# A change to a kernel

A Trainium2 kernel in Tile. Each change is traced through the code before it is run; then its result is given, and at the end why.

## The inputs

From the reference program:

~~~python
D_MODEL = 1024
BATCH = 1
SEQ = 512
DEPTH = 1
DEC_BATCH = 8
DEC_SEQ = 8
PAST_LEN = 4096
PAGE_SIZE = 128
N_HEADS = 8
QK_NOPE = 64
QK_ROPE = 32
QK_HEAD = QK_NOPE + QK_ROPE
V_HEAD = 64
Q_LORA = 384
KV_LORA = 256
ROPE_THETA = 10000.0
ATTN_SCALE = QK_HEAD ** -0.5
Q_BLOCK = 128
CONV_DIM = 512
CONV_WIDTH = 3
D_FF = int(math.ceil(8 * D_MODEL / 3 / 256)) * 256
ALPHA = (2.0 * DEPTH) ** 0.25
BETA = (8.0 * DEPTH) ** -0.25
LN_EPS = 1e-5
RMS_EPS = 1e-6
SPLITS = [Q_LORA, Q_LORA + KV_LORA, Q_LORA + KV_LORA + QK_ROPE, Q_LORA + KV_LORA + QK_ROPE + 3 * CONV_DIM]
N_IN = SPLITS[-1] + 2 * D_MODEL
kernel_name = 'hybrid_mla_shortconv_adaln_deepnorm_step'
_first_inputs = setup_inputs
_narrow_inputs = setup_inputs
~~~

The reference program's inputs, by name, type and shape:

~~~text
x_prompt: float32 [1, 512, 1024]
x_sample: float32 [8, 8, 1024]
cache_kv_latent: float32 [1, 320, 128, 256]
cache_k_rope: float32 [1, 320, 128, 32]
state_conv: float32 [1, 8, 2, 512]
page_table: int32 [8, 32]
c_prompt: float32 [1, 1024]
c_sample: float32 [8, 1024]
w_ada: float32 [1, 1024, 6144]
b_ada: float32 [1, 6144]
w_in: float32 [1, 1024, 4256]
q_norm_g: float32 [1, 384]
kv_norm_g: float32 [1, 256]
w_uq: float32 [1, 384, 768]
w_ukv: float32 [1, 256, 8, 128]
w_oa: float32 [1, 512, 1024]
conv_w: float32 [1, 3, 512]
w_oc: float32 [1, 512, 1024]
w_o: float32 [1, 1024, 1024]
ln1_g: float32 [1, 1024]
ln1_b: float32 [1, 1024]
w_ff1: float32 [1, 1024, 2816]
w_ff3: float32 [1, 1024, 2816]
w_ff2: float32 [1, 2816, 1024]
ln2_g: float32 [1, 1024]
ln2_b: float32 [1, 1024]
~~~

## The kernel

This version passes the check below. Parts that the changes do not touch are left out, as marked.

~~~python
import itertools
import numpy as np
import concourse.bass as bass
from concourse import mybir
F32 = mybir.dt.float32
F32R = mybir.dt.float32r
I32 = mybir.dt.int32
AF = mybir.ActivationFunctionType
ALU = mybir.AluOpType
AX = mybir.AxisListType
PSUM = bass.MemoryType.PSUM
D = 1024
SEQ = 512
NB = 8
NT = 8
NS = NB * NT
T = SEQ + NS
HT = T // 2
PB = SEQ - HT
HEADS = 8
QL = 384
KVL = 256
CD = 512
DFF = 2816
KFF = DFF // 128
PAST = 4096
PAGE = 128
NPAGES = PAST // PAGE
GP = 4
NG = NPAGES // GP
NRAW, AHEAD, NG2, PF, P3 = 7, 2, 8, 2, 0
GK = GP * PAGE
ALPHA = 2.0 ** 0.25
SCALE = 96.0 ** -0.5
LN_EPS = 1e-5
RMS_EPS = 1e-6
NEG = -1e30
MULT, ADD, SUB, MAX = ALU.mult, ALU.add, ALU.subtract, ALU.max
V_BADA, V_QG, V_KVG, V_CW, V_L1G, V_L1B, V_L2G, V_L2B, NV = 0, 48, 51, 53, 65, 73, 81, 89, 97
def build(tc, a):
# ... lines 41 to 43 left out
    dma = nc.sync.dma_start
    v = nc.vector
    g = nc.gpsimd
    def act(out, in_, func=AF.Copy, **kw):
        nc.scalar.activation(out=out, in_=in_, func=func, **kw)
    def tt(out, in0, in1, op, eng=None):
        return (eng or v).tensor_tensor(out=out, in0=in0, in1=in1, op=op)
    def split(src, hi, lo, eng=None):
        act(hi, src)
        tt(lo, src, hi.bitcast(F32), SUB, eng)
    pools = []
    def pool(name, **kw):
        p = tc.tile_pool(name=name, bufs=1, reuse_waits="tile", **kw)
        t = p.__enter__()
        pools.append((p, t))
        return t
    def close(t):
        p, u = pools.pop([x[1] for x in pools].index(t))
        p.__exit__(None, None, None)
    psp = pool("psp", space=PSUM)
    def ps_acc():
        return psp.tile([128, 512], F32, tag="acc", bufs=3, name="acc")
    def ps_sc():
        return psp.tile([128, 512], F32, tag="sc", bufs=3, name="sc")
    def ps_pv():
        return psp.tile([128, 512], F32, tag="pv", bufs=2, name="pv")
    base = pool("base")
    ident = base.tile([128, 128], F32, name="ident")
    ones = base.tile([128, 128], F32, name="ones")
    vec = base.tile([128, NV], F32, name="vec")
    ada = base.tile([128, 6, 8, 9], F32, name="ada")
    wp = [pool("w", side="right"), 3, 512, 3]
    def wload(src, n=1024, hl=None, tag="", to=None, eng=None):
        out, step = [], wp[2]
        if hl:
            to = [hl[0].tile([128, 1024], F32R, tag=x + tag, bufs=hl[1], name=x) for x in ("wh", "wl")]
        for c in range(0, n, step):
            m = min(step, n - c)
            raw = wp[0].tile([128, step], F32, tag="wr", bufs=wp[3], name="wr")
            dma(out=raw[:, :m], in_=src[:, c:c + m])
            if to:
                hi, lo = (t[:, c:c + m] for t in to)
            else:
                hi, lo = (wp[0].tile([128, step], F32R, tag=x, bufs=wp[1], name=x)[:, :m] for x in ("wh", "wl"))
            split(raw[:, :m], hi, lo, eng)
            out.append((hi, lo))
        return out
    def mm3(ps, wh, wl, xh, xl, start, stop):
        mm(ps, lhsT=wl, rhs=xh, start=start, stop=False)
        mm(ps, lhsT=wh, rhs=xl, start=False, stop=False)
        mm(ps, lhsT=wh, rhs=xh, start=False, stop=stop)
    Hp = pool("h")
    def htile(dt=F32R, n=2):
        return Hp.tile([128, n, 8, HT], dt, tag="h", bufs=2, name="h")
    def gpart(pss, piece, xss, c0, ks, n):
        for ps, xs in zip(pss, xss):
            for i, k in enumerate(ks):
                c = slice(c0 + 128 * i, c0 + 128 * i + 128)
                mm3(ps[:, :HT], piece[0][:, c], piece[1][:, c], *xs[k], k == 0, k == n - 1)
    def gemm(pss, w, xss, k0=0):
        per, n = w[0][0].shape[1] // 128, len(xss[0])
        for q in range(0, n, per):
            gpart(pss, w[(k0 + q) // per], xss, (k0 + q) % per * 128, range(q, min(q + per, n)), n)
    def halves(t):
        return [(t[:, 0, k], t[:, 1, k]) for k in range(t.shape[2])]
    def bc8(ap):
        return ap.unsqueeze(2).to_broadcast([128, NB, NT])
    def s88(ap):
        return ap.rearrange("p (b t) -> p b t", t=NT)
    def rsqrt(p, vv, out, table=True):
        s = p.tile([128, HT], F32, tag="rs", bufs=1, name="rs")
        r = p.tile([128, HT], F32, tag="rr", bufs=1, name="rr")
        for f in (lambda: nc.scalar.preload_act_table_set("natural_log_exp_and_others"),
                  lambda: nc.scalar.activation(out=s, in_=vv, func=AF.Ln),
                  lambda: nc.scalar.activation(out=r, in_=s, func=AF.Exp, scale=-0.5))[0 if table else 1:]:
            tc.keep_in_program_order(f())
        v.scalar_tensor_tensor(out=s, in0=vv, scalar=-0.5, in1=r, op0=MULT, op1=MULT)
        tt(s, s, r, MULT)
        v.scalar_tensor_tensor(out=out, in0=s, scalar=1.5, in1=r, op0=ADD, op1=MULT)
    def rms(p, ps, out, n):
        vv = p.tile([128, HT], F32, tag="rv", bufs=1, name="rv")
        v.tensor_scalar(out=vv, in0=ps, scalar1=D / n, scalar2=RMS_EPS, op0=MULT, op1=ADD)
        rsqrt(p, vv, out)
    OT = pool("ot", side="right")
    YP = pool("y", side="right")
    keep = pool("keep")
    qs2 = keep.tile([128, 2, HEADS, NS], F32, name="qs2")
    qsn, qsr = qs2[:, 0], qs2[:, 1]
    krn = keep.tile([128, NS], F32R, name="krn")
    cn = keep.tile([NS, KVL], F32, name="cn")
    cns = keep.tile([128, 2, NS], F32, name="cns")
    nm = keep.tile([128, 1], F32, name="nm")
    ptab = keep.tile([4 * NG, 2 * GP], I32, name="ptab")
    idx = keep.tile([128, 4 * NPAGES], I32, name="idx")
    lane = keep.tile([128, 1], I32, name="lane")
    sel = keep.tile([128, 128], F32, name="sel")
    CV = pool("conv", side="right")
    st = CV.tile([128, 4, NB, 2], F32, name="st")
    co = CV.tile([128, 4, 18], F32, name="co")
    sil = CV.tile([128, 8, 32], F32, name="sil")
    adas = CV.tile([128, 256], F32, name="adas")
    XP = pool("x")
    csb = XP.tile([128, 8, 32], F32, name="csb")
    dma(out=csb, in_=a["cT_vec"])
    act(sil, csb, AF.Silu)
    def ada_mm(u, p, bufs, ps=None):
        acc = (ps or ps_acc)()
        for k in range(8):
            wa = p.tile([128, 1024], F32, tag="wa", bufs=bufs, name="wa")
            dma(out=wa, in_=a["w_ada"][u - 2, k])
            for j in range(4):
                mm(acc[32 * j:32 * j + 32, :256], lhsT=sil[:, k], rhs=wa[:, 256 * j:256 * j + 256],
                   start=k == 0, stop=k == 7)
            yield 1
        act(adas, acc[:, :256])
        pt = (ps or ps_sc)()
        for q in range(2):
            nc.tensor.transpose(pt[:, 128 * q:128 * q + 128], adas[:, 128 * q:128 * q + 128], ident)
        bb = vec[:, V_BADA + 8 * u:V_BADA + 8 * u + 8].rearrange("p (j q) -> p j q", q=2)
        aa = ada[:, u].rearrange("p (j q) r -> p j q r", q=2)
        for q in range(2):
            tt(aa[:, :, q], pt[:, 128 * q:128 * q + 128].rearrange("p (j r) -> p j r", r=32)[:, :, 0:9],
               bb[:, :, q].unsqueeze(2).to_broadcast([128, 4, 9]), ADD)
        if u == 4:
            v.tensor_scalar(out=ada[:, u], in0=ada[:, u], scalar1=1.0, scalar2=None, op0=ADD)
        yield 1
    x = XP.tile([128, 8, T], F32, name="x")
    HA, HB = htile(), htile()
    hs = (halves(HA), halves(HB))
    early = [XP.tile([128, 2, 512], F32, name=f"wa{i}") for i in range(8)]
    for p, t, n in ((YP, "y", 4), (OT, "oh", 2), (OT, "ol", 2)):
        e = p.tile([128, n, 2, 512], F32, tag=t, bufs=1, name=f"wa{t}")
        early += [e[:, i] for i in range(n)]
    first = [[ps_acc(), ps_acc()], [ps_acc(), ps_sc()], [ps_sc(), ps_sc()]]
    with tc.manual_schedule(engines={mybir.EngineType.SP}):
        for q in range(4):
# ... lines 180 to 195 left out
            wh, wl = (XP.tile([128, 768], F32R, tag=t, bufs=2, name=t) for t in ("w1h", "w1l"))
            if q < 2:
                raw = XP.tile([128, 768], F32, tag="w1", bufs=4, name="w1")
# ... lines 199 to 209 left out
            for i in range(2):
                k, sh, sc = k0 + i, tm[:, i], tm[:, 2 + i]
                hf = XP.tile([128, T], F32, tag="hf", bufs=2, name="hf")
# ... lines 213 to 222 left out
    oTh, oTl = (OT.tile([128, 4, T], F32R, tag=t, bufs=1, name=t) for t in ("oh", "ol"))
    ytile = YP.tile([128, 2, 4, T], F32R, tag="y", bufs=1, name="yt")
    E = pool("e", side="right")
    qtab = E.tile([128, 2, T], F32, name="qtab")
    ckh = E.tile([128, 2, T], F32R, name="ckh")
    ckl = E.tile([128, 2, T], F32R, name="ckl")
    qlh = E.tile([128, 3, T], F32R, name="qlh")
    qll = E.tile([128, 3, T], F32R, name="qll")
    wukh = E.tile([128, 2, 512], F32R, name="wukh")
    wukl = E.tile([128, 2, 512], F32R, name="wukl")
    A2 = pool("a2")
    mask = A2.tile([128, SEQ], F32, name="mask")
    vt = A2.tile([128, 4, HEADS * 64], F32, name="vt")
    kts = [A2.tile([128, 2, SEQ], F32R, name=f"kt{o}") for o in range(2)]
    A2a = pool("a2a")
    kvf = A2a.tile([128, 2, T], F32, name="kvf")
    rst = A2a.tile([128, T], F32, name="rst")
    krt = A2a.tile([128, T], F32, name="krt")
    kra = A2a.tile([128, T], F32, name="kra")
    krb = A2a.tile([128, T], F32, name="krb")
    krh = A2a.tile([128, NS], F32R, name="krh")
    MT = {"kv": (0, 2), "kr": (2, 1), "q": (3, 3), "conv": (6, 12), "gc": (18, 8), "ga": (26, 8)}
    def win(i):
        return wload(a["w_in"][i - 3])
    def dense(w, fn):
        pss = [ps_acc(), ps_acc()]
        gemm(pss, w, hs)
        for h_ in range(2):
            fn(pss[h_][:, :HT], h_, slice(h_ * HT, h_ * HT + HT))
    sls = [slice(0, HT), slice(HT, T)]
    sq = [A2a.tile([128, T], F32, name=f"sq{i}") for i in range(2)]
    for c in range(2):
        for ps, sl in zip(first[c], sls):
            act(kvf[:, c, sl], ps[:, :HT])
            act(sq[c][:, sl], ps[:, :HT], AF.Square)
    for h_ in range(2):
        sl = slice(h_ * HT, h_ * HT + HT)
        tt(sq[0][:, sl], sq[0][:, sl], sq[1][:, sl], ADD)
        ps = ps_sc()
# ... lines 262 to 266 left out
        dma(out=a["lat"][c], in_=kvf[:, c])
        split(kvf[:, c], ckh[:, c], ckl[:, c])
    dma(out=krt, in_=a["krtab"])
    dma(out=nm, in_=a["nm"])
    for ps, sl in zip(first[2], sls):
# ... lines 272 to 275 left out
    dma(out=a["krope"], in_=kra[0:32])
# ... lines 277 to 282 left out
    dma(out=qtab, in_=a["qtab"])
    qf3 = [A2a.tile([128, T], F32, tag="qf3", bufs=2, name="qf3") for c in range(3)]
    qsum = A2a.tile([128, T], F32, name="qsum")
    for c in range(3):
        qg = vec[:, V_QG + c:V_QG + c + 1]
        def ev(ps, h_, sl, c=c, qg=qg):
            s = qsum if c == 0 else sq[1]
            act(s[:, sl], ps, AF.Square)
            if c:
                tt(qsum[:, sl], qsum[:, sl], sq[1][:, sl], ADD)
            act(qf3[c][:, sl], ps, AF.Copy, scale=qg)
        dense(win(3 + c), ev)
        split(qf3[c], qlh[:, c], qll[:, c])
    for h_ in range(2):
        sl = slice(h_ * HT, h_ * HT + HT)
        ps = ps_sc()
# ... lines 299 to 304 left out
        ps = ps_sc()
# ... lines 306 to 311 left out
    ps = ps_sc()
# ... lines 313 to 315 left out
    for c in range(2):
        wukr = wp[0].tile([128, 512], F32, tag="wr", bufs=wp[3], name="wr")
        dma(out=wukr, in_=a["w_uk"][:, c])
        split(wukr, wukh[:, c], wukl[:, c], g)
    dma(out=idx, in_=a["pages_b"])
    dma(out=lane, in_=a["lane"])
    dma(out=ptab, in_=a["pages"])
    v.tensor_scalar(out=idx, in0=idx, scalar1=32, scalar2=None, op0=MULT)
    tt(idx, idx, lane.to_broadcast([128, 4 * NPAGES]), ADD)
    dma(out=mask, in_=a["mask"])
    dma(out=sel, in_=a["sel"])
    close(A2a)
    dma(out=st, in_=a["state"])
    def conv_unit(i):
        c0 = MT["conv"][0] + 3 * i
        cs = CV.tile([128, T], F32, tag="cs", bufs=1, name="cs")
        up = CV.tile([128, 594], F32, tag="up", bufs=1, name="up")
        cy = CV.tile([128, 594], F32, tag="cy", bufs=1, name="cy")
        upS = up[:, 514:].rearrange("p (b t) -> p b t", t=NT + 2)
        cyS = cy[:, 514:].rearrange("p (b t) -> p b t", t=NT + 2)
        dense(win(c0), lambda ps, h_, sl: act(cs[:, sl], ps))
        yield 1
        g.memset(up[:, 0:2], 0.0)
        g.tensor_copy(out=upS[:, :, 0:2], in_=st[:, i])
        def ev(ps, h_, sl):
            if h_ == 0:
                tt(up[:, 2:2 + HT], ps, cs[:, sl], MULT)
            else:
                tt(up[:, 2 + HT:514], ps[:, :PB], cs[:, HT:SEQ], MULT)
                tt(upS[:, :, 2:], s88(ps[:, PB:]), s88(cs[:, SEQ:]), MULT)
        dense(win(c0 + 1), ev)
        g.tensor_copy(out=co[:, i, 0:2], in_=up[:, 512:514])
        g.tensor_copy(out=co[:, i, 2:18].rearrange("p (b t) -> p b t", t=2), in_=upS[:, :, NT:])
        wc = [vec[:, V_CW + 3 * i + k:V_CW + 3 * i + k + 1] for k in range(3)]
        v.tensor_scalar(out=cy[:, :592], in0=up[:, 0:592], scalar1=wc[0], scalar2=None, op0=MULT)
        for k in (1, 2):
            v.scalar_tensor_tensor(out=cy[:, :592], in0=up[:, k:592 + k], scalar=wc[k], in1=cy[:, :592],
                                   op0=MULT, op1=ADD)
        yield 1
        yf = cs
        def ev(ps, h_, sl):
            if h_ == 0:
                tt(yf[:, sl], ps, cy[:, sl], MULT)
            else:
                tt(yf[:, HT:SEQ], ps[:, :PB], cy[:, HT:SEQ], MULT)
                tt(s88(yf[:, SEQ:]), s88(ps[:, PB:]), cyS[:, :, :NT], MULT)
        dense(win(c0 + 2), ev)
        split(yf, ytile[:, 0, i], ytile[:, 1, i])
        if i == 3:
            dma(out=a["conv"], in_=co)
        yield 1
    def fill_conv():
        for i in range(4):
            yield from conv_unit(i)
    gates = {}
    def fill_gates():
        gc = gates["gc"]
        for j in range(8):
            dense(win(MT["gc"][0] + j), lambda ps, h_, sl: act(gc[:, j, sl], ps))
            yield 1
        act(gc, gc, AF.Sigmoid)
        for j2 in range(4):
            w = wload(a["w_oc"][j2])
            for jj in range(2):
                j = 2 * j2 + jj
                pss = [ps_acc(), ps_acc()]
                gemm(pss, w, [[(ytile[:, 0, k, sl], ytile[:, 1, k, sl]) for k in range(4)] for sl in sls], 4 * jj)
                for ps, sl in zip(pss, sls):
                    tt(gc[:, j, sl], gc[:, j, sl], ps[:, :HT], MULT)
            yield 1
        ga = gates["ga"] = YP.tile([128, 8, T], F32, tag="y", bufs=1, name="ga")
        for j in range(8):
            dense(win(MT["ga"][0] + j), lambda ps, h_, sl: act(ga[:, j, sl], ps))
            yield 1
        act(ga, ga, AF.Sigmoid)
        yield 1
    def fill_ada():
        for u in range(2, 6):
            yield from ada_mm(u, CV, 2)
    E2 = pool("e2", side="right")
    A2b = pool("a2b")
    g.memset(qsn, 0.0)
    g.memset(qsr, 0.0)
    def q_unit(h):
        o = h % 2
        raw = E2.tile([128, QL], F32, tag="wqr", bufs=2, name="wqr")
        hi = E2.tile([128, QL], F32R, tag="wqh", bufs=2, name="wqh")
        lo = E2.tile([128, QL], F32R, tag="wql", bufs=2, name="wql")
        dma(out=raw, in_=a["w_uq"][h])
        split(raw, hi, lo)
        qf = E2.tile([128, T], F32, tag="qf", bufs=1, name="qf")
        for h_ in range(2):
            sl = slice(h_ * HT, h_ * HT + HT)
            ps = ps_sc()
            gemm([ps], [(hi, lo)], [[(qlh[:, k, sl], qll[:, k, sl]) for k in range(3)]])
            tt(qf[:, sl], ps[:, :HT], qtab[:, o, sl], MULT)
        qhl = E2.tile([128, 2, SEQ], F32R, tag="qhl", bufs=2, name="qhl")
# ... lines 413 to 418 left out
    def prompt_units():
        for pr in range(4):
# ... lines 421 to 428 left out
            for o in range(2):
# ... lines 430 to 432 left out
                S = A2b.tile([128, 1280], F32, tag="S", bufs=2, name="S")
                Ss.append(S)
                sm = A2b.tile([128, 4, 4], F32, tag="sm", bufs=2, name="sm")
# ... lines 436 to 452 left out
            for kb in range(4):
                n = SEQ - 128 * kb
                pts = {}
                for o in (1, 0):
# ... lines 457 to 460 left out
                    pts[o] = A2b.tile([128, SEQ], F32, tag="pt", bufs=4, name="pt")
# ... lines 462 to 466 left out
            split(po, oTh[:, pr, :SEQ], oTl[:, pr, :SEQ])
            yield 1
    ring = {"raw": (0, NRAW, 5), "kr": (0, 3, 2)}
    def ring_tile(name, shape, dt=F32):
        i, n, early = ring[name]
        ring[name] = ((i + 1) % n, n, early)
        return (RP if i < early else gates["a3"]).tile(shape, dt, tag=f"{name}{i}", bufs=1, name=name)
    def load(pa, gg):
        pages = {}
        if gg < 0:
            return pages
        i = pa * NG + gg
        _, vs = nc.values_load_multi_w_load_instructions(
            ptab[i:i + 1, :], engines=[mybir.EngineType.SP], min_val=0, max_val=n_pool - 1,
            skip_runtime_bounds_check_because="a page table holds indices of the pool")
        for e in (1, 0):
            raw = pages[e] = ring_tile("raw", [128, GP, 512])
            for j in range(GP):
                dma(out=raw[:, j], in_=a["page"][bass.ds(vs[GP * e + j], 1)].rearrange("a p d -> p (a d)"))
        kr = pages["kr"] = ring_tile("kr", [128, GK])
        for j in range(GP):
            i = pa * NPAGES + GP * gg + j
            g.indirect_dma_start(kr[:, 128 * j:128 * j + 128], None, a["krT"],
                                 bass.IndirectOffsetOnAxis(ap=idx[:, i:i + 1], axis=0))
        return pages
    def prepare(wk):
        qa = RP.tile([128, 2, NB, NS], F32, name="qa")
        qr = RP.tile([128, 2, 4, 2, NS], F32R, name="qr")
        qsh, qsl = (wp[0].tile([128, 512], F32R, tag=t, bufs=wp[1], name=t).rearrange("p (h q) -> p h q", q=NS)
                    for t in ("wh", "wl"))
        split(qsn, qsh, qsl)
        qf_ = qr.rearrange("p i a e q -> p (i a) e q")
        zero = sel[:, :NS].unsqueeze(1).to_broadcast([128, 8, NS])
        act(qf_[64:128, :, 0], zero[64:128], scale=0.0)
        act(qf_[0:64, :, 1], zero[0:64], scale=0.0)
        ps = ps_sc()
        mm(ps, lhsT=sel, rhs=qsr, start=True, stop=True)
        for e in range(2):
            src = ps[64 * e:64 * e + 64].rearrange("p (h a e t) -> p e a h t", a=4, e=2, t=NT)[:, e]
            d = qr[64 * e:64 * e + 64].rearrange("p i a e (h t) -> p i e a h t", t=NT)[:, :, e]
            act(d[:, 0], src)
            tt(d[:, 1], src, d[:, 0].bitcast(F32), SUB)
        for c in range(2):
            ps = ps_sc()
            for k in range(4):
                (wh, wl), w0 = wk[k // 2], 256 * (k % 2) + 128 * c
                hh = slice(2 * k, 2 * k + 2)
                mm3(ps[:, 128 * k:128 * k + 128], wh[:, w0:w0 + 128], wl[:, w0:w0 + 128], qsh[:, hh], qsl[:, hh],
                    True, True)
            act(qa[:, c].rearrange("p b (h t) -> p h b t", t=NT), ps.rearrange("p (h b t) -> p h b t", h=HEADS, t=NT))
        return qa, qr
    def sample_units(A3, qa, qr, pages):
        smask = A3.tile([128, 4, NS], F32, name="smask")
        dma(out=smask, in_=a["smask"])
        def rows(e):
            return slice(64 * e, 64 * e + 64)
        def scores(pa, gg, pages):
            ps = ps_sc()
            new = gg < 0
            n = NS if new else GK
            if new:
                smt[pa] = A3.tile([128, 8, NG + 1], F32, tag="sm", bufs=2, name="sm")
                kx = krn
            else:
                krh = A3.tile([128, GK], F32R, tag="krh", bufs=1, name="krh")
                kx = A3.tile([128, GK], F32R, tag="krx", bufs=2, name="krx")
                act(krh, pages["kr"])
                v.scalar_tensor_tensor(out=kx, in0=krh.bitcast(F32), scalar=nm, in1=pages["kr"], op0=MULT, op1=ADD)
            for c in range(2):
                for e in range(2):
                    rhs = cns[:, c] if new else pages[e][:, :, 128 * c:128 * c + 128]
                    mm(ps[rows(e), :n], lhsT=qa[:, c, 2 * pa + e], rhs=rhs, start=c == 0, stop=False)
            for i in (1, 0):
                mm(ps[:, :n], lhsT=qr[:, i, pa].rearrange("p e q -> p (e q)"), rhs=kx, start=False, stop=i == 0)
            return ps
        def values(pa, gg, ps, pages):
            sm = smt[pa]
            mx, gm, nb, ls, ll, cx = [sm[:, i] for i in range(6)]
            g0, g1 = slice(gg, gg + 1), slice(gg + 1, gg + 2)
            new = gg < 0
            k, np_, nj = (NS, NS, 1) if new else (GK, 128, GP)
            S = A3.tile([128, GK], F32, tag="S", bufs=2, name="S")
            if new:
                v.tensor_tensor_reduce(out=S[:, :NS], in0=ps[:, :NS], in1=smask[:, pa], scale=1.0, scalar=-3e38,
                                       op0=ADD, op1=MAX, accum_out=mx[:, g1])
            else:
                v.reduce_max(out=gm[:, g1], in_=ps, axis=AX.X)
                tt(mx[:, g1], mx[:, g0], gm[:, g1], MAX)
            v.tensor_scalar(out=nb[:, g1], in0=mx[:, g1], scalar1=-SCALE, scalar2=None, op0=MULT)
            act(S[:, :k], (S if new else ps)[:, :k], AF.Exp, bias=nb[:, g1], scale=SCALE,
                accum_out=(ll if new else ls)[:, g1])
            pt = ps_sc()
            for j in range(nj):
                nc.tensor.transpose(pt[:np_, 128 * j:128 * j + 128], S[:, np_ * j:np_ * j + np_], ident)
            pT = A3.tile([128, GP, 2, NS], F32, tag="pT", bufs=2, name="pT")
            src = pt[:np_, :128 * nj].rearrange("p (j e q) -> p j e q", j=nj, e=2)
            act(pT[:np_, :nj], src)
            pv = ps_pv()
            for j in range(nj):
                for e in range(2):
                    rhs = cn if new else pages[e][:, j, 256:]
                    mm(pv[rows(e), :KVL], lhsT=pT[:np_, j, e], rhs=rhs, start=j == 0, stop=j == nj - 1)
            if new:
                acct[pa] = A3.tile([128, KVL], F32, tag="acc", bufs=2, name="acc")
                act(acct[pa], pv[:, :KVL])
                return
            act(cx[:, g1], mx[:, g0], AF.Exp, bias=nb[:, g1], scale=SCALE)
            v.scalar_tensor_tensor(out=ll[:, g1], in0=ll[:, g0], scalar=cx[:, g1], in1=ls[:, g1], op0=MULT, op1=ADD)
            acc = acct[pa]
            v.scalar_tensor_tensor(out=acc, in0=acc, scalar=cx[:, g1], in1=pv[:, :KVL], op0=MULT, op1=ADD)
            if gg < NG - 1:
                return
            v.reciprocal(out=sm[:, 7, 0:1], in_=ll[:, NG:NG + 1])
            v.tensor_scalar(out=acc, in0=acc, scalar1=sm[:, 7, 0:1], scalar2=None, op0=MULT)
            pt = ps_sc()
            for c in range(2):
                nc.tensor.transpose(pt[:, 128 * c:128 * c + 128], acc[:, 128 * c:128 * c + 128], ident)
            for c in range(2):
                act(qs2[:, c].rearrange("p h (a e t) -> p a e h t", a=4, e=2)[:, pa],
                    pt[:, 128 * c:128 * c + 128].rearrange("p (e h t) -> p e h t", e=2, t=NT))
        def latent(ol2, p0, p1):
            c = slice(2 * NT * p0, 2 * NT * p1)
            for i in range(2):
                split(qs2[:, i, :, c], ol2[:, 0, i, :, c], ol2[:, 1, i, :, c])
        smt, acct = {}, {}
        nxt = scores(*units[0], pages[0])
        for i, u in enumerate(units):
            if len(pages) <= i + AHEAD < len(units):
                pages.append(load(*units[i + AHEAD]))
            if i == len(units) - 1:
                ol2 = ring_tile("raw", [128, 2, 2, HEADS, NS], F32R)
                wv2 = ring_tile("raw", [128, 2, 1024], F32R)
                wv = wload(a["w_uv"], to=(wv2[:, 0], wv2[:, 1]))
                latent(ol2, 0, 3)
            cur, nxt = nxt, scores(*units[i + 1], pages[i + 1]) if i + 1 < len(units) else None
            values(*u, cur, pages[i])
            yield 1
        latent(ol2, 3, 4)
        olh, oll = (ol2[:, i].rearrange("p c h q -> p (c h) q") for i in range(2))
        ps = ps_sc()
        for pr in range(4):
            for c in range(2):
                ws = slice(128 * pr, 128 * pr + 128)
                hh = slice(8 * c + 2 * pr, 8 * c + 2 * pr + 2)
                mm3(ps[:, 128 * pr:128 * pr + 128], wv[c][0][:, ws], wv[c][1][:, ws], olh[:, hh], oll[:, hh], c == 0, c == 1)
        src = ps.rearrange("p (a e q) -> p e a q", a=4, e=2)
        for e in range(2):
            split(src[rows(e), e], oTh[rows(e), :, SEQ:], oTl[rows(e), :, SEQ:])
        yield 1
    M, wo = [], []
    def to_m(j, h_, w, p, bufs=2):
        sl = slice(h_ * HT, h_ * HT + HT)
        ps = ps_acc()
        gemm([ps], w, [[(oTh[:, k, sl], oTl[:, k, sl]) for k in range(4)]])
        mf = p.tile([128, HT], F32, tag="mf", bufs=bufs, name="mf")
        tt(mf, gates["ga"][:, j, sl], ps[:, :HT], MULT)
        tt(mf, mf, gates["gc"][:, j, sl], ADD)
        split(mf, M[h_][:, 0, j], M[h_][:, 1, j])
    def woa(j, eng=None):
        return wload(a["w_oa"][j // 2][:, 512 * (j % 2):512 * (j % 2) + 512], 512, eng=eng)
    def fill_oa():
        M.append(htile())
        for j in range(8):
            to_m(j, 0, woa(j), gates["a3"])
            yield 0.25
        wo.append(wload(a["w_o"][0]))
    def fill_ca():
        ad = fill_ada()
        for _ in fill_conv():
            for _ in range(3):
                next(ad, None)
            yield 1
        for _ in ad:
            pass
    def merge(s, f, nf, ns):
        done, i = 0, 0
        while i < ns and next(s, None) is not None:
            i += 1
            while done * ns < i * nf:
                u = next(f, None)
                if u is None:
                    break
                done += u
    S, F = prompt_units(), fill_ca()
    merge(S, F, 12, 18)
    for _ in F:
        pass
    close(E2)
    close(E)
    close(CV)
    gates["pool"] = pool("gc", side="right")
    gates["gc"] = gates["pool"].tile([128, 8, T], F32, name="gct")
    RP = pool("raw", side="right")
    F = itertools.chain(fill_gates(), fill_oa())
    units = [(pa, gg) for pa in range(4) for gg in range(-1, NG)]
    with tc.manual_schedule(engines={mybir.EngineType.SP}):
        for _ in range(PF):
            next(F)
        wk2 = ring_tile("raw", [128, 2, 1024], F32R)
        wk = wload(a["w_ukT"], to=(wk2[:, 0], wk2[:, 1]))
        pages = [load(*u) for u in units[:3]]
        next(S)
        qa, qr = prepare(wk)
        merge(S, F, P3, 1)
        close(A2b)
        close(A2)
        A3 = gates["a3"] = pool("a3")
        merge(sample_units(A3, qa, qr, pages), F, 21 - PF - P3, 37)
        for _ in F:
            pass
    close(RP)
    close(A3)
    close(keep)
    XB = pool("xb")
    xr = XB.tile([128, 8, T], F32, name="xr")
    rst1 = XB.tile([128, T], F32, name="rst1")
    l1 = XB.tile([128, 2, 8], F32, name="l1")
    WO = pool("wo")
    LN = pool("ln")
    for k in range(0, 8, 2):
        dma(out=xr[:, k:k + 2], in_=a["xT"][:, k:k + 2])
        g.tensor_scalar(out=xr[:, k:k + 2], in0=xr[:, k:k + 2], scalar1=ALPHA, scalar2=None, op0=MULT)
    def residual(ps, j, h_, gate):
        sl = slice(h_ * HT, h_ * HT + HT)
        if h_ == 0:
            v.scalar_tensor_tensor(out=xr[:, j, sl], in0=ps, scalar=gate[:, 0:1], in1=xr[:, j, sl], op0=MULT, op1=ADD)
        else:
            sg = LN.tile([128, NS], F32, tag="sg", bufs=1, name="sg")
            tt(s88(sg), s88(ps[:, PB:]), bc8(gate[:, 1:9]), MULT)
            v.scalar_tensor_tensor(out=xr[:, j, HT:SEQ], in0=ps[:, :PB], scalar=gate[:, 0:1], in1=xr[:, j, HT:SEQ],
                                   op0=MULT, op1=ADD)
            tt(xr[:, j, SEQ:], xr[:, j, SEQ:], sg, ADD)
    last = tc.keep_in_program_order
    class Norm:
        def __init__(self, h_, j0):
            self.sl = slice(h_ * HT, h_ * HT + HT)
            self.h_, self.j0 = h_, j0
            self.d = [xr[:, j, self.sl] for j in range(8)]
        def scratch(self, tag, bufs=1):
            return LN.tile([128, HT], F32, tag=tag, bufs=bufs, name=tag)
        def rows(self, product, gate, hooks={}):
            d, j0 = self.d, self.j0
            ssum = self.ssum = self.scratch("ssum")
            for j in range(j0):
                ps = product(j)
                if j in hooks:
                    hooks[j]()
                residual(ps, j, self.h_, gate[:, j])
                if j:
                    tt(ssum, ssum if j > 1 else d[0], d[j], ADD)
            if j0 == 8:
                return
            ahead = [product(j0)]
            ps = ps_sc()
            last(mm(ps[:, :HT], lhsT=ones, rhs=ssum, start=True, stop=True))
            mu = self.scratch("mu")
            act(mu, ps[:, :HT], AF.Copy, scale=8.0 / j0)
            for j in (*range(j0, 8), *range(j0)):
                tt(d[j], d[j], mu, SUB, g if j in (1, 3) else v)
            qs = self.scratch("qs")
            act(qs, d[0], AF.Square)
            for j in (2, 1, 4, 3, 5)[:j0 - 1]:
                sq_ = self.scratch("sq", 2)
                act(sq_, d[j], AF.Square)
                tt(qs, qs, sq_, ADD, g if j == 1 else v)
            p1, p2 = ps_sc(), ps_sc()
            for j in range(j0, 8):
                if j < 7:
                    ahead.append(product(j + 1))
                residual(ahead.pop(0), j, self.h_, gate[:, j])
                sq_ = self.scratch("sq", 2)
                act(sq_, d[j], AF.Square)
                if j < 7:
                    last(mm(p1[:, :HT], lhsT=ones, rhs=d[j], start=j == j0, stop=False))
                    tt(qs, qs, sq_, ADD, g)
            self.p1, self.p2, self.qs, self.sq = p1, p2, qs, sq_
        def sums(self):
            last(mm(self.p1[:, :HT], lhsT=ones, rhs=self.d[7], start=False, stop=True))
            last(mm(self.p2[:, :HT], lhsT=ones, rhs=self.qs, start=True, stop=False))
            mm(self.p2[:, :HT], lhsT=ones, rhs=self.sq, start=False, stop=True)
        def center(self):
            ps = ps_sc()
            mm(ps[:, :HT], lhsT=ones, rhs=self.ssum, start=True, stop=True)
            mu = self.scratch("mu")
            act(mu, ps[:, :HT], AF.Copy, scale=1.0)
            self.qs = self.scratch("qs")
            for j in range(8):
                tt(self.d[j], self.d[j], mu, SUB)
                sq_ = self.scratch("sq", 2) if j else self.qs
                act(sq_, self.d[j], AF.Square)
                if j:
                    tt(self.qs, self.qs, sq_, ADD)
# ... lines 759 to 779 left out
    gs = LN.tile([128, 8, 9], F32, tag="gs", bufs=1, name="gs")
    bs = LN.tile([128, 8, 9], F32, tag="bs", bufs=1, name="bs")
    def bc9(c):
        return vec[:, c:c + 8].unsqueeze(2).to_broadcast([128, 8, 9])
# ... lines 784 to 788 left out
    for h_ in range(2):
        def product(j, h_=h_):
            if wo[j] is None:
                wo[j] = wload(a["w_o"][j], hl=(WO, 7), tag="o")
            ps = ps_acc()
            gemm([ps], wo[j], [halves(M[h_])])
            return ps[:, :HT]
# ... lines 796 to 798 left out
        if h_ == 0:
# ... lines 800 to 811 left out
            FG = pool("g", side="right")
            place = [FG.tile([128, T], F32R, name=f"g{i}") for i in range(NG2)]
# ... lines 814 to 816 left out
        def mod(j, sl, d, h_=h_, H2=H2, rst=rst):
            hf = LN.tile([128, HT], F32, tag="mf", bufs=2, name="hf2")
            m = PB if h_ else HT
            f, hi, lo = hf[:, :m], H2[:, 0, j, :m], H2[:, 1, j, :m]
            v.scalar_tensor_tensor(out=f, in0=d[:, :m], scalar=gs[:, j, 0:1], in1=rst[:, :m], op0=MULT, op1=MULT)
            act(hi, f, AF.Identity, bias=bs[:, j, 0:1])
            v.scalar_tensor_tensor(out=lo, in0=f, scalar=bs[:, j, 0:1], in1=hi.bitcast(F32), op0=ADD, op1=SUB)
        def samples(rst=rst, H2=H2):
            f = LN.tile([128, 8, NS], F32, tag="mfs", bufs=1, name="mfs")
            f4 = f.rearrange("p j (b t) -> p j b t", t=NT)
            tt(f, xr[:, :, SEQ:], rst[:, PB:].unsqueeze(1).to_broadcast([128, 8, NS]), MULT)
            for c, op in ((gs, MULT), (bs, ADD)):
                tt(f4, f4, c[:, :, 1:9].unsqueeze(3).to_broadcast([128, 8, NB, NT]), op)
            split(f, H2[:, 0, :, PB:], H2[:, 1, :, PB:])
# ... lines 831 to 834 left out
    LN = L2
    FP = pool("f")
    lent = place[NG2 - 8:]
    place = place[:-8] + [FP.tile([128, T], F32R, name=f"f{i}") for i in range(2 * KFF - NG2)] + lent
    fhl = [(place[2 * j], place[2 * j + 1]) for j in range(KFF)]
    def ff(j, h_, w1, w3):
        sl = slice(h_ * HT, h_ * HT + HT)
        p1 = ps_acc()
        gemm([p1], w1, [h2[h_]])
        p3 = ps_sc()
        gemm([p3], w3, [h2[h_]])
        s = LN.tile([128, HT], F32, tag="mf", bufs=3, name="s")
        act(s, p1[:, :HT], AF.Silu)
        tt(s, s, p3[:, :HT], MULT)
        split(s, fhl[j][0][:, sl], fhl[j][1][:, sl])
    def wlent(src):
        out = []
        raw = wp[0].tile([128, 1024], F32, tag="wr", bufs=2, name="wr")
        dma(out=raw, in_=src)
        for c in range(2):
            out.append(tuple(lent.pop(0)[:, :512] for _ in range(2)))
            split(raw[:, 512 * c:512 * c + 512], *out[-1])
        return out
# ... lines 858 to 871 left out
        def __init__(self):
            self.n = {}
        def tile(self, shape, dt, tag, bufs, name):
            i = self.n.get(tag, 0)
            self.n[tag] = i + 1
            k = self.names.index(tag + str(i % bufs) if bufs > 1 else tag)
            return lnt[:, k // 8, k % 8, :shape[1]]
    LN = Scratch()
    hooks = {}
    for h_ in range(2):
        sl = slice(h_ * HT, h_ * HT + HT)
        def product(j, sl=sl):
            ps = ps_acc()
            for k0 in (0, 8, 16):
                kn = min(8, KFF - k0)
                (wh, wl), = wload(a["w_ff2"][j][:, k0 * 128:(k0 + kn) * 128], kn * 128)
                for k in range(kn):
                    c = slice(k * 128, k * 128 + 128)
                    f = fhl[k0 + k]
                    mm3(ps[:, :HT], wh[:, c], wl[:, c], f[0][:, sl], f[1][:, sl], k0 + k == 0, k0 + k == KFF - 1)
            return ps[:, :HT]
        n = Norm(h_, 6)
        n.rows(product, ada[:, 5], hooks)
        def finish(n=n, table=not h_):
            rst = n.scratch("rst")
            def put(j, sl, d):
                sc, bi = vec[:, V_L2G + j:V_L2G + j + 1], vec[:, V_L2B + j:V_L2B + j + 1]
                tt(d, d, rst, MULT, g if j in (1, 5) else v)
                if j in (3, 5, 7):
                    (g if j in (3, 5) else v).tensor_scalar(out=d, in0=d, scalar1=sc, scalar2=bi, op0=MULT, op1=ADD)
                else:
                    act(d, d, AF.Identity, scale=sc, bias=bi)
                if j % 2:
                    dma(out=a["y"][:, j - 1:j + 1, sl], in_=xr[:, j - 1:j + 1, sl])
# ... lines 906 to 911 left out
def rope_consts():
    inv = (10000.0 ** (-np.arange(0, 32, 2) / 32)).astype(np.float32)
    pos = np.concatenate([np.arange(SEQ), np.tile(PAST + np.arange(NT), NB)]).astype(np.float32)
    ang = pos[:, None] * inv[None, :]
    c, s = np.cos(ang).T, np.sin(ang).T
    cos = np.concatenate([c, c], 0).astype(np.float32)
    sin = np.concatenate([-s, s], 0).astype(np.float32)
    one = np.ones((64, T), np.float32)
    qtab = np.stack([np.concatenate([one, cos, sin], 0), np.concatenate([cos, sin, one], 0)], 1)
    krtab = np.concatenate([sin, sin, cos, cos], 0)
    return qtab, krtab
def mtiles(w):
    k, n = w.shape
    return w.reshape(k // 128, 128, n // 128, 128).transpose(2, 1, 0, 3).reshape(n // 128, 128, k)
def pairs(t):
    n, p, k = t.shape
    return t.reshape(n // 2, 2, p, k).transpose(0, 2, 1, 3).reshape(n // 2, p, 2 * k)
def cols(w):
    return w.reshape(-1, 128).T
# ... lines 931 to 946 left out
    wq, wkv, wkr, wb, wc, wvc, wga, wgc = [w[:, o[n]:o[n + 1]] for n in range(8)]
# ... lines 948 to 952 left out
    r["w_in"] = mtiles(np.concatenate([wkv, sw, sw, wkr, wkr, wq] + conv + [wgc, wga], 1))
# ... lines 954 to 956 left out
    hs = []
# ... lines 958 to 966 left out
    r["w_oa"], r["w_oc"] = pairs(mtiles(i["w_oa"][0])), pairs(mtiles(i["w_oc"][0]))
    r["w_o"] = mtiles(i["w_o"][0])
# ... lines 969 to 978 left out
    pt = i["page_table"]
# ... lines 980 to 991 left out
    sm = np.full((128, 4, NS), NEG, np.float32)
    for pa in range(4):
# ... lines 994 to 997 left out
OUTS = {"y": (128, 8, T), "lat": (2, 128, T), "krope": (32, T), "conv": (128, 4, 18)}
def unpack(o):
    y = o["y"].transpose(2, 1, 0).reshape(T, D)
    lat = o["lat"].reshape(KVL, T).T
    kr = o["krope"].T
    cv = o["conv"].transpose(2, 1, 0).reshape(18, CD)
    arr = np.ascontiguousarray
    return (arr(y[:SEQ].reshape(1, SEQ, D)), arr(y[SEQ:].reshape(NB, NT, D)),
            arr(lat[:SEQ].reshape(1, 1, SEQ, KVL)), arr(kr[:SEQ].reshape(1, 1, SEQ, 32)),
            arr(cv[:2].reshape(1, 1, 2, CD)),
            arr(lat[SEQ:].reshape(1, NB, NT, KVL)), arr(kr[SEQ:].reshape(1, NB, NT, 32)),
            arr(cv[2:].reshape(1, NB, 2, CD)))
def kernel(**inputs):
# ... lines 1011 to 1016 left out
    for k, x in arrays.items():
        aps[k[3:-5]] = nc.dram_tensor(k, x.shape, mybir.dt.from_np(x.dtype), kind="ExternalInput").ap()
    for k, s in OUTS.items():
        aps[k] = nc.dram_tensor(f"out_{k}_dram", s, F32, kind="ExternalOutput").ap()
# ... lines 1021 to 1025 left out
~~~

## The check

Each version is built for the chip and then run in the instruction-level simulator with its race detector on. The run must end, and the outputs must be finite and agree with the reference within bounds. A version can fail by a data race, a semaphore race, a deadlock, NaN or inf, wrong values, a read of memory that it has not written, or a refusal by the build. The simulator fills memory that was never written with NaN and refuses most reads of bytes that still belong to an earlier tile. Tile gives a tile its slot at its first write; tiles of one tag take their slots in the order in which the code first writes them, while other ready work may be reordered; a deadlock over slots is found when the kernel is built.

## Change 1, to the kernel above

~~~diff
--- before.py
+++ after.py
@@ -73,14 +73,14 @@
     vec = base.tile([128, NV], F32, name="vec")
     ada = base.tile([128, 6, 8, 9], F32, name="ada")
     wp = [pool("w", side="right"), 3, 512, 3]
-    def wload(src, n=1024, hl=None, tag="", to=None, eng=None):
+    def wload(src, n=1024, hl=None, tag="", to=None, eng=None, q=None):
         out, step = [], wp[2]
         if hl:
             to = [hl[0].tile([128, 1024], F32R, tag=x + tag, bufs=hl[1], name=x) for x in ("wh", "wl")]
         for c in range(0, n, step):
             m = min(step, n - c)
             raw = wp[0].tile([128, step], F32, tag="wr", bufs=wp[3], name="wr")
-            dma(out=raw[:, :m], in_=src[:, c:c + m])
+            (q or dma)(out=raw[:, :m], in_=src[:, c:c + m])
             if to:
                 hi, lo = (t[:, c:c + m] for t in to)
             else:
@@ -368,27 +368,34 @@
         for i in range(4):
             yield from conv_unit(i)
     gates = {}
+    wq = nc.scalar.dma_start
+    def dense_chunks(i, dst):
+        w = wload(a["w_in"][i - 3], q=wq)
+        pss = [ps_acc(), ps_acc()]
+        for p in range(2):
+            gpart(pss, w[p], hs, 0, range(4 * p, 4 * p + 4), 8)
+            if p:
+                for ps, sl in zip(pss, sls):
+                    act(dst[:, sl], ps[:, :HT])
+            yield 1
     def fill_gates():
         gc = gates["gc"]
         for j in range(8):
-            dense(win(MT["gc"][0] + j), lambda ps, h_, sl: act(gc[:, j, sl], ps))
-            yield 1
+            yield from dense_chunks(MT["gc"][0] + j, gc[:, j])
         act(gc, gc, AF.Sigmoid)
         for j2 in range(4):
-            w = wload(a["w_oc"][j2])
+            w = wload(a["w_oc"][j2], q=wq)
             for jj in range(2):
                 j = 2 * j2 + jj
                 pss = [ps_acc(), ps_acc()]
                 gemm(pss, w, [[(ytile[:, 0, k, sl], ytile[:, 1, k, sl]) for k in range(4)] for sl in sls], 4 * jj)
                 for ps, sl in zip(pss, sls):
                     tt(gc[:, j, sl], gc[:, j, sl], ps[:, :HT], MULT)
-            yield 1
+                yield 1
         ga = gates["ga"] = YP.tile([128, 8, T], F32, tag="y", bufs=1, name="ga")
         for j in range(8):
-            dense(win(MT["ga"][0] + j), lambda ps, h_, sl: act(ga[:, j, sl], ps))
-            yield 1
+            yield from dense_chunks(MT["ga"][0] + j, ga[:, j])
         act(ga, ga, AF.Sigmoid)
-        yield 1
     def fill_ada():
         for u in range(2, 6):
             yield from ada_mm(u, CV, 2)
@@ -479,7 +486,7 @@
         _, vs = nc.values_load_multi_w_load_instructions(
             ptab[i:i + 1, :], engines=[mybir.EngineType.SP], min_val=0, max_val=n_pool - 1,
             skip_runtime_bounds_check_because="a page table holds indices of the pool")
-        for e in (1, 0):
+        for e in range(2):
             raw = pages[e] = ring_tile("raw", [128, GP, 512])
             for j in range(GP):
                 dma(out=raw[:, j], in_=a["page"][bass.ds(vs[GP * e + j], 1)].rearrange("a p d -> p (a d)"))
@@ -515,36 +522,31 @@
                     True, True)
             act(qa[:, c].rearrange("p b (h t) -> p h b t", t=NT), ps.rearrange("p (h b t) -> p h b t", h=HEADS, t=NT))
         return qa, qr
-    def sample_units(A3, qa, qr, pages):
+    def sample_stage(A3, qa, qr, pages, fill):
         smask = A3.tile([128, 4, NS], F32, name="smask")
         dma(out=smask, in_=a["smask"])
         def rows(e):
             return slice(64 * e, 64 * e + 64)
-        def scores(pa, gg, pages):
+        def rotary(pages):
+            krh = A3.tile([128, GK], F32R, tag="krh", bufs=1, name="krh")
+            kx = A3.tile([128, GK], F32R, tag="krx", bufs=2, name="krx")
+            act(krh, pages["kr"])
+            v.scalar_tensor_tensor(out=kx, in0=krh.bitcast(F32), scalar=nm, in1=pages["kr"], op0=MULT, op1=ADD)
+            return kx
+        def scores(pa, gg, pages, kx):
             ps = ps_sc()
             new = gg < 0
             n = NS if new else GK
             if new:
                 smt[pa] = A3.tile([128, 8, NG + 1], F32, tag="sm", bufs=2, name="sm")
-                kx = krn
-            else:
-                krh = A3.tile([128, GK], F32R, tag="krh", bufs=1, name="krh")
-                kx = A3.tile([128, GK], F32R, tag="krx", bufs=2, name="krx")
-                act(krh, pages["kr"])
-                v.scalar_tensor_tensor(out=kx, in0=krh.bitcast(F32), scalar=nm, in1=pages["kr"], op0=MULT, op1=ADD)
             for c in range(2):
                 for e in range(2):
                     rhs = cns[:, c] if new else pages[e][:, :, 128 * c:128 * c + 128]
                     mm(ps[rows(e), :n], lhsT=qa[:, c, 2 * pa + e], rhs=rhs, start=c == 0, stop=False)
             for i in (1, 0):
                 mm(ps[:, :n], lhsT=qr[:, i, pa].rearrange("p e q -> p (e q)"), rhs=kx, start=False, stop=i == 0)
-            return ps
-        def values(pa, gg, ps, pages):
-            sm = smt[pa]
-            mx, gm, nb, ls, ll, cx = [sm[:, i] for i in range(6)]
+            mx, gm, nb, ls, ll, cx = [smt[pa][:, i] for i in range(6)]
             g0, g1 = slice(gg, gg + 1), slice(gg + 1, gg + 2)
-            new = gg < 0
-            k, np_, nj = (NS, NS, 1) if new else (GK, 128, GP)
             S = A3.tile([128, GK], F32, tag="S", bufs=2, name="S")
             if new:
                 v.tensor_tensor_reduce(out=S[:, :NS], in0=ps[:, :NS], in1=smask[:, pa], scale=1.0, scalar=-3e38,
@@ -553,14 +555,25 @@
                 v.reduce_max(out=gm[:, g1], in_=ps, axis=AX.X)
                 tt(mx[:, g1], mx[:, g0], gm[:, g1], MAX)
             v.tensor_scalar(out=nb[:, g1], in0=mx[:, g1], scalar1=-SCALE, scalar2=None, op0=MULT)
-            act(S[:, :k], (S if new else ps)[:, :k], AF.Exp, bias=nb[:, g1], scale=SCALE,
+            act(S[:, :n], (S if new else ps)[:, :n], AF.Exp, bias=nb[:, g1], scale=SCALE,
                 accum_out=(ll if new else ls)[:, g1])
+            if not new:
+                act(cx[:, g1], mx[:, g0], AF.Exp, bias=nb[:, g1], scale=SCALE)
+                v.scalar_tensor_tensor(out=ll[:, g1], in0=ll[:, g0], scalar=cx[:, g1], in1=ls[:, g1],
+                                       op0=MULT, op1=ADD)
+            return S
+        def turn(pa, gg, S):
+            np_, nj = (NS, 1) if gg < 0 else (128, GP)
             pt = ps_sc()
             for j in range(nj):
                 nc.tensor.transpose(pt[:np_, 128 * j:128 * j + 128], S[:, np_ * j:np_ * j + np_], ident)
             pT = A3.tile([128, GP, 2, NS], F32, tag="pT", bufs=2, name="pT")
-            src = pt[:np_, :128 * nj].rearrange("p (j e q) -> p j e q", j=nj, e=2)
-            act(pT[:np_, :nj], src)
+            act(pT[:np_, :nj], pt[:np_, :128 * nj].rearrange("p (j e q) -> p j e q", j=nj, e=2))
+            return pT
+        def values(pa, gg, pT, pages):
+            new = gg < 0
+            np_, nj = (NS, 1) if new else (128, GP)
+            g1 = slice(gg + 1, gg + 2)
             pv = ps_pv()
             for j in range(nj):
                 for e in range(2):
@@ -570,17 +583,16 @@
                 acct[pa] = A3.tile([128, KVL], F32, tag="acc", bufs=2, name="acc")
                 act(acct[pa], pv[:, :KVL])
                 return
-            act(cx[:, g1], mx[:, g0], AF.Exp, bias=nb[:, g1], scale=SCALE)
-            v.scalar_tensor_tensor(out=ll[:, g1], in0=ll[:, g0], scalar=cx[:, g1], in1=ls[:, g1], op0=MULT, op1=ADD)
             acc = acct[pa]
-            v.scalar_tensor_tensor(out=acc, in0=acc, scalar=cx[:, g1], in1=pv[:, :KVL], op0=MULT, op1=ADD)
-            if gg < NG - 1:
-                return
-            v.reciprocal(out=sm[:, 7, 0:1], in_=ll[:, NG:NG + 1])
-            v.tensor_scalar(out=acc, in0=acc, scalar1=sm[:, 7, 0:1], scalar2=None, op0=MULT)
+            v.scalar_tensor_tensor(out=acc, in0=acc, scalar=smt[pa][:, 5, g1], in1=pv[:, :KVL], op0=MULT, op1=ADD)
+            if gg == NG - 1:
+                sm = smt[pa]
+                v.reciprocal(out=sm[:, 7, 0:1], in_=sm[:, 4, NG:NG + 1])
+                v.tensor_scalar(out=acc, in0=acc, scalar1=sm[:, 7, 0:1], scalar2=None, op0=MULT)
+        def attended(pa):
             pt = ps_sc()
             for c in range(2):
-                nc.tensor.transpose(pt[:, 128 * c:128 * c + 128], acc[:, 128 * c:128 * c + 128], ident)
+                nc.tensor.transpose(pt[:, 128 * c:128 * c + 128], acct[pa][:, 128 * c:128 * c + 128], ident)
             for c in range(2):
                 act(qs2[:, c].rearrange("p h (a e t) -> p a e h t", a=4, e=2)[:, pa],
                     pt[:, 128 * c:128 * c + 128].rearrange("p (e h t) -> p e h t", e=2, t=NT))
@@ -589,7 +601,7 @@
             for i in range(2):
                 split(qs2[:, i, :, c], ol2[:, 0, i, :, c], ol2[:, 1, i, :, c])
         smt, acct = {}, {}
-        nxt = scores(*units[0], pages[0])
+        S = scores(*units[0], pages[0], krn)
         for i, u in enumerate(units):
             if len(pages) <= i + AHEAD < len(units):
                 pages.append(load(*units[i + AHEAD]))
@@ -598,9 +610,17 @@
                 wv2 = ring_tile("raw", [128, 2, 1024], F32R)
                 wv = wload(a["w_uv"], to=(wv2[:, 0], wv2[:, 1]))
                 latent(ol2, 0, 3)
-            cur, nxt = nxt, scores(*units[i + 1], pages[i + 1]) if i + 1 < len(units) else None
-            values(*u, cur, pages[i])
-            yield 1
+            more = i + 1 < len(units)
+            if more:
+                kx = krn if units[i + 1][1] < 0 else rotary(pages[i + 1])
+            pT = turn(*u, S)
+            fill(2 * i)
+            if more:
+                S = scores(*units[i + 1], pages[i + 1], kx)
+            values(*u, pT, pages[i])
+            fill(2 * i + 1)
+            if u[1] < 0 and u[0] or not more:
+                attended(u[0] - 1 if more else u[0])
         latent(ol2, 3, 4)
         olh, oll = (ol2[:, i].rearrange("p c h q -> p (c h) q") for i in range(2))
         ps = ps_sc()
@@ -612,7 +632,6 @@
         src = ps.rearrange("p (a e q) -> p e a q", a=4, e=2)
         for e in range(2):
             split(src[rows(e), e], oTh[rows(e), :, SEQ:], oTl[rows(e), :, SEQ:])
-        yield 1
     M, wo = [], []
     def to_m(j, h_, w, p, bufs=2):
         sl = slice(h_ * HT, h_ * HT + HT)
@@ -622,14 +641,14 @@
         tt(mf, gates["ga"][:, j, sl], ps[:, :HT], MULT)
         tt(mf, mf, gates["gc"][:, j, sl], ADD)
         split(mf, M[h_][:, 0, j], M[h_][:, 1, j])
-    def woa(j, eng=None):
-        return wload(a["w_oa"][j // 2][:, 512 * (j % 2):512 * (j % 2) + 512], 512, eng=eng)
+    def woa(j, eng=None, q=None):
+        return wload(a["w_oa"][j // 2][:, 512 * (j % 2):512 * (j % 2) + 512], 512, eng=eng, q=q)
     def fill_oa():
         M.append(htile())
         for j in range(8):
-            to_m(j, 0, woa(j), gates["a3"])
-            yield 0.25
-        wo.append(wload(a["w_o"][0]))
+            to_m(j, 0, woa(j, q=wq), gates["a3"])
+            yield 1
+        wo.append(wload(a["w_o"][0], q=wq))
     def fill_ca():
         ad = fill_ada()
         for _ in fill_conv():
@@ -660,18 +679,23 @@
     F = itertools.chain(fill_gates(), fill_oa())
     units = [(pa, gg) for pa in range(4) for gg in range(-1, NG)]
     with tc.manual_schedule(engines={mybir.EngineType.SP}):
-        for _ in range(PF):
+        for _ in range(2 * PF):
             next(F)
         wk2 = ring_tile("raw", [128, 2, 1024], F32R)
         wk = wload(a["w_ukT"], to=(wk2[:, 0], wk2[:, 1]))
         pages = [load(*u) for u in units[:3]]
         next(S)
         qa, qr = prepare(wk)
-        merge(S, F, P3, 1)
         close(A2b)
         close(A2)
-        A3 = gates["a3"] = pool("a3")
-        merge(sample_units(A3, qa, qr, pages), F, 21 - PF - P3, 37)
+    A3 = gates["a3"] = pool("a3")
+    extra = 48 - 2 * PF - len(units)
+    def fill(s):
+        i = s // 2
+        if s % 2 or (i + 1) * extra // len(units) > i * extra // len(units):
+            next(F, None)
+    with tc.manual_schedule(engines={mybir.EngineType.SP, mybir.EngineType.PE}):
+        sample_stage(A3, qa, qr, pages, fill)
         for _ in F:
             pass
     close(RP)
~~~

### Trace

1. The hunks in order.
- `wload` gains `q=None`; the `wr` loads may leave on another queue.
- `wq = nc.scalar.dma_start` and `dense_chunks` are new: tags `wr`, `wh`, `wl` and two `acc` banks held over a yield.
- `fill_gates` yields per half product, per `jj` in the `w_oc` part, and no longer after the last sigmoid.
- `load` writes e=0 before e=1.
- `sample_units` becomes `sample_stage`, split into `rotary`, `scores` (with softmax), `turn`, `values`, `attended`; it touches tags `sc`, `pv`, `S`, `pT`, `krh`, `krx`, `sm`, `acc`.
- The unit loop calls `fill` twice per trip.
- `woa` and `fill_oa` use `wq` and yield 1.
- The driver takes `2 * PF` fill steps first, drops `merge(S, F, P3, 1)`, opens `a3` outside the block, and puts PE in the manual schedule too.

2. Names and operands. `sls` is set before `fill_gates`. `wq` in `build` is separate from the host-side `wq, wkv, ...`. The Trainium skill's DMA page allows plain copies from ACT as hardware-generated DMAs; `wr` is F32 from F32, with no cast or accumulation, so the queue is legal. In `sample_stage`, `S` is assigned and therefore local; the outer generator `S` is not disturbed. `cx` is `sm[:, 5]` and `ll` is `sm[:, 4]`, and `values` uses `smt[pa][:, 5, g1]` and `sm[:, 4, NG:NG + 1]`: the same bytes as before.

3. Are the fill steps counted rightly? gc gives 8*2 = 16, `w_oc` 4*2 = 8, ga 16, oa 8: 48 in all. PF = 2, so 4 are taken first and exactly two dense products are complete. `units` has 4*9 = 36 members, so `extra` = 48-4-36 = 8. `fill(2i)` fires when `(i+1)*8//36` steps, eight times; `fill(2i+1)` fires 36 times. 4+8+36 = 48. The final `for _ in F` runs only `wo.append(wload(a["w_o"][0], q=wq))`. The sigmoid on `ga` runs when the generator goes on to `fill_oa`, before `to_m` reads `gates["ga"]`.

4. `dense_chunks` by hand: `w` has two pieces of 512 columns. At p=0, `gpart(pss, w[0], hs, 0, range(0, 4), 8)` starts both banks with `k == 0`. At p=1, range(4, 8) takes columns 0, 128, 256, 384 of `w[1]` and stops at k=7. `hs[h][k]` is the same list that `gemm` used. Each accumulator has its own bank, so matmuls of the sample path between the halves clear no bits of it. The evacuation `act(dst[:, sl], ps[:, :HT])` comes only at p=1. Correct.

5. Can the held `acc` banks lock a fixed PE order? There are three slots. Product j holds two over one yield, and the sample path takes only `sc` and `pv`; the loop body has no `ps_acc`. The next product takes the third slot and one that its predecessor's ACT copy frees; that copy depends only on earlier PE work. `wh`/`wl` also have three slots: two pieces held, the next product's first in the third, its second when `w[0]` is done. No later PE instruction is awaited.

6. `sc`, three slots, in write order: ps0, pt0, ps1, pt1, and so on. pt(i) takes the slot of ps(i-1), read by softmax(i-1), which S(i-1) needed before turn(i-1). ps(i+1) takes the slot of pt(i-1), copied into pT(i-1), which values(i-1) consumed earlier on PE. The extra pt of `attended` only rotates the slots; each displaced tile again has readers that need nothing later on PE.

7. SBUF rotation. `S` has two slots: S(i+1) is written after turn(i) is coded and replaces S(i-1). `pT` two: pT(i) replaces pT(i-2). `krx` two and `krh` one: rotary(i+1) comes after scores(i) has read kx(i); krh is dead after the vector op. `sm` two: smt[1] is made at i=8 while smt[0] is still needed by values(0,7); two slots hold both, and smt[2] replaces smt[0] at i=17. `acct[1]` is made at i=9, then `attended(0)` reads `acct[0]`; also two.

8. Statistics order. In `scores`, gg=-1 writes `mx` and `ll` at column 0. For gg=0, `mx[:, g0]` is column 0 and `cx`, `ll` go to column 1, then `values` scales `acc` by that same column. For gg=7, `ll` column 8 is written in scores(i+1) one step before `values` reads `NG`. `acc` updates stay in unit order. The recurrence is unchanged.

9. `attended` timing: at i=9, 18, 27 it takes pa 0, 1, 2, and at i=35 pa 3. `latent(ol2, 0, 3)` runs at i=35 before `turn`, so it needs pa 0 to 2, all written by i=27. `latent(ol2, 3, 4)` follows `attended(3)`. Every `qs2` column is rewritten before it is split.

10. The raw ring: wk2 takes slot 0, units 1 and 2 take 1 to 4, unit 3 (loaded at i=1) takes 5 and 6 from `a3`, unit 4 (at i=2) takes 0 and 1. Slot 0 belonged to wk2, read by `prepare`; slot 1 to unit 1, whose values run at i=1. At the end 1+64 = 65 tiles have gone by, so `ol2` takes slot 65%7 = 2 and `wv2` slot 3. Those held tiles 58 (unit 32) and 59 (unit 33), while units 34 and 35 hold 5, 6, 0, 1. Free in time. The swap of e is harmless, since `pages[e]` and `vs[GP * e + j]` move together.

11. Two queues now feed `wr`. The `w_uv` load on SP at i=35 comes after every page load, and its splits need only slot 3, free after unit 33. The oa loads on ACT behind it wait for slots freed by those splits. ACT is not in the manual set, so its DMA issues need not stand in front of a copy that they await. No cycle appears.

12. Reuse by later tiles. `ga` takes the `y` slot after the last `w_oc` product, which precedes it on PE. M's `htile` takes HA's slot after the last ga product. `to_m` for half 0 reads oTh columns 0 to 287, all prompt columns, so the sample split at `SEQ:` is not involved.

13. The removed `merge(S, F, P3, 1)` with P3 = 0 still called `next(s)` once. Was that a real unit? `merge(S, F, 12, 18)` takes up to 18 and `next(S)` a nineteenth. Were there a twentieth, `split(po, oTh[:, pr, :SEQ], ...)` for pr=3 would be lost and oTh read unwritten. The yields inside `prompt_units` are partly left out. What prints is `close(E2)` and `close(E)` after the 18th; if that means that all q tiles, `qhl` included, are finished with by then, no score work is left. In that case the remainder is the value loop, the final split and its `yield 1`, which one `next(S)` covers unless a yield hides inside that loop. This stays open, not shown as a fault.

14. Weighing: counts, slots, banks and data order close on printed lines. The riskiest new access is the pair of accumulators held over a yield under a fixed PE order, closed by three `acc` slots and a sample path that uses none. The chief doubt is step 13, then a slot cycle at build with PE in program order. The forecast is that the version passes.

Verdict before the run: it passes the check (chance of passing: 66 in 100).

### Result

The version read memory that it had not written, or went out of bounds.

~~~text
RuntimeError: Attempt to read data for sbuf tensor oh_538 (id: 60) accessed memory that's potentially conflicting with
  - waoh_114 (line 175, 
~~~

## Trying a fix

Step 13 found it. `oh_538` is `oTh`; line 175 belongs to `waoh_114`, the earlier holder, before the cut. Row 3's half-0 words, 1728 to 2015, lie within its 2048. The repair supplies the twentieth unit before `close(A2b)`, while its tiles live; `P3` itself can go.

~~~diff
--- before.py
+++ after.py
@@ -687,4 +687,5 @@
         next(S)
         qa, qr = prepare(wk)
+        next(S)
         close(A2b)
         close(A2)
~~~

The added `next(S)` stands where the removed `merge` advanced the generator with `P3` at 0, so the last prompt unit writes row 3 of `oTh` and `oTl` before `to_m` reads it. The fill count stays 48, and no pool grows. The build already accepted the fixed PE order; the unit comes before that block, so its extra `sc` and `pv` uses add little risk. A hidden fault in the later sample stage or final products remains possible. Chance of passing: 86 in 100.

The patched version passed the check.

The pass confirms that one more advance of `S`, taken before `close(A2b)`, was missing; the patched version was not run on a chip. The patch cures the fault, since the last prompt unit is emitted again, and gives up no part of the change. `for _ in S: pass` at the same place would also mend it. The forecast's "extra `sc` and `pv` uses" guesses at left-out lines of `prompt_units`.

## Why change 1 failed

The deciding rule is the check's own: most reads of bytes that still belong to an earlier tile are refused, this one included. Before the change, the `while` test of `merge` supplied the last advance, 18 + 1 + 1 = 20, though it took nothing from `F`. The change deleted that call, so the generator stopped at its nineteenth yield and the `split` of the last trip, `pr` = 3, was never emitted. A chip would be harmed too, by the code: no instruction writes those prompt columns, so the last head pair's output would be whatever the bytes held before (not run).

The trace in hindsight. Step 13 found the place and named the right consequence, but left it open and did not count it as a fault. It held that after `close(E2)` the remainder "is the value loop, the final split and its `yield 1`, which one `next(S)` covers unless a yield hides inside that loop".

Printed numbers spoke against that: `merge(S, F, 12, 18)`, `next(S)` and `merge(S, F, P3, 1)` make 20 advances, which is five for each trip of `for pr in range(4)` if the trips yield alike, while 19 does not divide by four. The end of the `qhl` pool does not count yields. Nothing after the nineteenth advance drained `S`, although `F` is drained by `for _ in F`.

Step 12 checked which columns `to_m` reads, "all prompt columns", but not that slice k = 3 had a writer. Step 14 ranked step 13 as the chief doubt and still forecast a pass. The recounted ring, fill and slot numbers of steps 3, 6, 7 and 10 hold.

To carry over. When a change deletes a call that steps a generator, count the advances before and after against the units it must emit, or drain it where its last unit is due; a fill count of zero does not make the call empty.
